# A change to a kernel

A Trainium2 kernel in raw Bass. Each change is traced through the code before it is run; then its result is given, and at the end why.

## The inputs

From the reference program:

~~~python
D_MODEL = 1024
BATCH = 1
SEQ = 1024
DEPTH = 1
NORM_EPS = 1e-6
RWKV_HEAD = 64
RWKV_HEADS = 8
RWKV_DIM = RWKV_HEADS * RWKV_HEAD
DECAY_LORA = 64
ICLR_LORA = 64
GATE_LORA = 160
GN_EPS = 64e-5
MLA_HEADS = 8
Q_LORA = 256
KV_LORA = 128
NOPE_DIM = 64
ROPE_DIM = 32
V_DIM = 64
ROPE_THETA = 10000.0
Q_BLOCK = 128
D_FF = 4 * D_MODEL
RWKV_SIZES = (RWKV_DIM, RWKV_DIM, RWKV_DIM, DECAY_LORA, ICLR_LORA, GATE_LORA)
RWKV_COLS = 3 * RWKV_DIM + DECAY_LORA + ICLR_LORA + GATE_LORA
IN_SIZES = (RWKV_COLS, Q_LORA, KV_LORA, ROPE_DIM, D_MODEL, D_MODEL)
IN_COLS = RWKV_COLS + Q_LORA + KV_LORA + ROPE_DIM + 2 * D_MODEL
kernel_name = 'hybrid_rwkv7_mla_gated_block'
_drawn_inputs = setup_inputs
def setup_inputs(seed: int = 0) -> dict:
    key = jax.random.key(seed)
    ks = jax.random.split(key, 32)
    f32 = jnp.float32
    L = DEPTH
    def nrm(k, shape, scale):
        return jax.random.normal(k, shape, f32) * scale
    def gain(k, shape):
        return 1.0 + 0.05 * jax.random.normal(k, shape, f32)
    return {
        'x': jax.random.normal(ks[0], (BATCH, SEQ, D_MODEL), f32),
        'positions': jnp.broadcast_to(jnp.arange(SEQ, dtype=jnp.int32)[None, :], (BATCH, SEQ)),
        'norm_mix': gain(ks[1], (L, D_MODEL)),
        'w_in': nrm(ks[2], (L, D_MODEL, IN_COLS), D_MODEL ** -0.5),
        'mu_shift': jax.random.uniform(ks[3], (L, RWKV_COLS), f32, 0.0, 1.0),
        'w0': jax.random.uniform(ks[4], (L, RWKV_DIM), f32, -6.0, 1.0),
        'w_up': nrm(ks[5], (L, DECAY_LORA, RWKV_DIM), 0.5 * DECAY_LORA ** -0.5),
        'a0': nrm(ks[6], (L, RWKV_DIM), 0.5),
        'a_up': nrm(ks[7], (L, ICLR_LORA, RWKV_DIM), 0.5 * ICLR_LORA ** -0.5),
        'g_up': nrm(ks[8], (L, GATE_LORA, RWKV_DIM), GATE_LORA ** -0.5),
        'k_k': 0.85 + 0.05 * jax.random.normal(ks[9], (L, RWKV_DIM), f32),
        'k_a': gain(ks[10], (L, RWKV_DIM)),
        'r_k': nrm(ks[11], (L, RWKV_HEADS, RWKV_HEAD), 0.1),
        'ln_w': gain(ks[12], (L, RWKV_DIM)),
        'ln_b': nrm(ks[13], (L, RWKV_DIM), 0.02),
        'w_o_rwkv': nrm(ks[14], (L, RWKV_DIM, D_MODEL), RWKV_DIM ** -0.5),
        'q_norm': gain(ks[15], (L, Q_LORA)),
        'w_uq': nrm(ks[16], (L, Q_LORA, MLA_HEADS * (NOPE_DIM + ROPE_DIM)), Q_LORA ** -0.5),
        'kv_norm': gain(ks[17], (L, KV_LORA)),
        'w_ukv': nrm(ks[18], (L, KV_LORA, MLA_HEADS * (NOPE_DIM + V_DIM)), KV_LORA ** -0.5),
        'w_o_mla': nrm(ks[19], (L, MLA_HEADS * V_DIM, D_MODEL), (MLA_HEADS * V_DIM) ** -0.5),
        'w_out': nrm(ks[20], (L, D_MODEL, D_MODEL), D_MODEL ** -0.5),
        'norm_ffn': gain(ks[21], (L, D_MODEL)),
        'w_ff_up': nrm(ks[22], (L, D_MODEL, D_FF), D_MODEL ** -0.5),
        'w_ff_down': nrm(ks[23], (L, D_FF, D_MODEL), D_FF ** -0.5),
        'norm_final': gain(ks[24], (D_MODEL,)),
    }
def setup_inputs(seed=0):
    import zlib
    import numpy as np
    out = dict(_drawn_inputs(seed))
    spreads = {}
    factors = {'w_up': 7.22,
     'k_k': 29.616,
     'k_a': 3.076,
     'ln_w': 17.054,
     'ln_b': 40.959,
     'q_norm': 8.0,
     'kv_norm': 8.0,
     'norm_ffn': 3.563,
     'r_k': 3.512}
    for name, (base, spread) in spreads.items():
        noise = np.random.default_rng([zlib.crc32(name.encode()), seed]).standard_normal(out[name].shape)
        drawn = base * np.exp(spread * noise) if base else spread * noise
        out[name] = jnp.asarray(drawn.astype(out[name].dtype))
    for name, factor in factors.items():
        out[name] = (out[name] * factor).astype(out[name].dtype)
    return out
~~~

## The kernel

This version passes the check below. Parts that the changes do not touch are left out, as marked.

~~~python
import numpy as np
import concourse.bass as bass
from concourse import mybir
from contextlib import ExitStack
F32, F32R, I32 = mybir.dt.float32, mybir.dt.float32r, mybir.dt.int32
ALU = mybir.AluOpType
ACT = mybir.ActivationFunctionType
AXX = mybir.AxisListType.X
P = 128
T, D, FF = 1024, 1024, 4096
NT, KD, NF = T // P, D // P, FF // P
HALF = 512
NH = 8
# ... lines 14 to 19 left out
QL, KVL, ROPE, NOPE, VD = 256, 128, 32, 64, 64
CC = QL + KVL + ROPE
QH = NOPE + ROPE
# ... lines 23 to 31 left out
SM_SCALE = float(QH) ** -0.5
# ... lines 33 to 84 left out
        self.sem, self.base, self.n = sem, 0, 0
# ... lines 86 to 95 left out
class Again:
    def __init__(self, sem, start):
        self.sem, self.start = sem, start
    def __call__(self, n):
        return self.sem, self.start + n
# ... lines 101 to 137 left out
def program(nc, a, out):
# ... lines 139 to 151 left out
    with ctx:
# ... lines 153 to 168 left out
        uq_raw, ukv_raw = place(187, ("uq_raw", [P, 2, NH * QH], F32), ("ukv_raw", [P, NH * P], F32))
# ... lines 170 to 181 left out
        qT, kT = place(99, ("qT", [P, NH, T], F32), ("kT", [P, NH, T], F32))
# ... lines 183 to 254 left out
        for w, at in (("A11", 179), ("A22", 183), ("A12", 59), ("S3", 63), ("S2", 67), ("S1", 187), ("S4", 191)):
# ... lines 256 to 289 left out
        ps = [ctx.enter_context(nc.psum_tensor(f"bank{i}", [P, 512], F32)) for i in range(8)]
# ... lines 291 to 322 left out
        s_qd = sem("tables_and_qkv_evacuated_dve")
        s_rs = sem("q_rope_summed")
        s_rd = sem("rope_rows_spread")
# ... lines 326 to 339 left out
        s_cst2 = sem("masks_made")
# ... lines 341 to 363 left out
        s_rk = sem("rk_products")
        s_bs = sem("bonus_summed")
        s_ew = sem("rwkv_chunk_ready")
        s_bo = sem("bones_made")
        s_lm = sem("L_products")
        s_lea = sem("L_evacuated_act")
        s_led = sem("L_evacuated_dve")
        s_ls = sem("L_stored")
        s_lp = sem("L_by_problem")
        s_x0 = sem("inverse_identity")
        s_xd = sem("inverse_done")
        s_xst = sem("inverse_stored")
        s_zz = sem("inverse_loaded")
        s_z0z = sem("zz_zeroed")
        s_v = sem("v_reloaded")
        s_ln = sem("ln_loaded")
        s_msk = sem("chunk_masks")
        s_tn = sem("naturals_transposed")
        s_nat = sem("naturals_evacuated")
        s_pr = [sem(f"products_head{h}") for h in range(2)]
        s_m = [sem(f"products_masked_head{h}") for h in range(2)]
        s_ibm = sem("inverse_block_products")
        s_iba = sem("inverse_blocks_evacuated_act")
        s_ibd = sem("inverse_blocks_evacuated_dve")
        s_wm = sem("mv_product")
        s_we = sem("mv_evacuated")
        s_twm = sem("solved_mv_product")
        s_tw = sem("solved_mv_evacuated")
        s_tam = sem("solved_a_product")
        s_tat = sem("solved_a_evacuated")
        s_sbd = sem("state_block_diagonal")
        s_um = sem("u_product")
        s_us = sem("u_ready")
        s_sm = sem("state_product")
        s_st = sem("state_ready")
        s_ym = sem("y_product")
        s_yc = sem("y_centered")
        s_ysq = sem("y_squared")
        s_yv = sem("y_variance")
        s_ysr = sem("y_squares_summed")
        s_yr = sem("y_root")
        s_yn = sem("y_normed")
        s_bv = sem("bonus_made")
        s_pn = sem("y_with_bonus")
        s_ytm = sem("y_transposed")
        s_yt = sem("yT_evacuated")
        s_gup = sem("gup_loaded")
        s_gm = sem("g_product")
        s_ge = sem("g_evacuated")
        s_or = sem("o_reloaded")
        s_yg = sem("yg_product")
        s_po = sem("branches_projected")
        s_mt = sem("merged_sum")
        s_mgh = sem("merged_hi_done")
        s_mgl = sem("merged_lo_done")
        s_hx = sem("x_reloaded")
        s_hm = sem("h_product")
        s_h = sem("h_added")
        s_nf = sem("norm_ffn_then_norm_final_loaded")
        s_f = sem("up_products")
        s_fr = sem("f_relu")
        s_fe = sem("f_squared")
        s_c1 = sem("first_product_copied")
        s_add = sem("f_blocks_added")
        s_xc = sem("f_sums")
        s_acc = sem("down_added")
        s_fin = sem("rows_finished")
        s_fir = sem("final_inverse_roots")
        s_out = sem("out_stored")
        s_hst = Again(s_spo, 16)
        s_bt, s_bn = Again(s_vt, 2), Again(s_vcol, 1)
        s_raw = Again(s_mx, 64)
        s_ts = Again(s_sc, 64)
        s_tp = Again(s_rsum, 2)
        s_ua = [Again(s_x[6 + b], 16) for b in range(2)]
        s_ub = [Again(s_w[b], 224) for b in range(2)]
        s_ws = Again(s_ex, 96)
        s_uph, s_upl = Again(s_uh, 3 + KD), Again(s_ul, 3 + KD)
        s_kept = {1: Again(s_gs[0], 112), 2: Again(s_gs[1], 96), 3: Again(s_spv, 64), 4: Again(s_spg, 16 * G_STORES), 5: Again(s_ls, 192),
                6: Again(s_xst, 32), 7: Again(s_zz, 128)}
# ... lines 444 to 449 stand in the diff
        s_hT, s_hTh, s_hTl = Again(s_tr, 2 * KD), Again(s_hi, 2 * KD), Again(s_lo, 2 * KD)
        dch, ach, pch = Chain(sem("dve_chain")), Chain(sem("act_chain")), Chain(sem("pool_chain"))
        x_d = a["x"][0].rearrange("(i p) d -> i p d", p=P)
        win = a["w_in"][0].rearrange("(k p) n -> p k n", p=P)
        def of_half(x, g):
            return x.rearrange("p (w i) -> p w i", w=2)[:, :, 4 * g:4 * g + 4]
        def c_bank(g, c):
            return ((0, 1, 2), (3, 0, 1))[g][c]
        def uq_parts(dst, src):
            heads = src.rearrange("p (h q) -> p h q", q=QH)
            rope = dst[:, 0:2 * 2 * P].rearrange("p (g w h d) -> p g w h d", g=2, w=2, d=ROPE)
            by_group = heads.rearrange("p (g h) q -> p g h q", g=2)
            half = ROPE // 2
            return [(rope[:, :, 0], by_group[:, :, :, NOPE:QH]),
                    (rope[:, :, 1, :, 0:half], by_group[:, :, :, NOPE + half:QH]),
                    (rope[:, :, 1, :, half:ROPE], by_group[:, :, :, NOPE:NOPE + half]),
                    (dst[:, 2 * 2 * P:].rearrange("p (h c) -> p h c", c=NOPE), heads[:, :, 0:NOPE])]
        def y_bank(i):
            return 6 if i == NT - 1 else 7
        def g_bank(n):
            return (1, 3, 4, 5)[n % 4]
        def yT_bank(i):
            return 7 if i < NT - 4 else 2 * (i % 2)
        def kt(x):
            return x.rearrange("p (k t) -> p k t", t=P)
        def tr_bank(i, w):
            return 4 + 2 * (i % 2) + w
        with nc.Block() as block:
            @block.sync
            def _(sp):
                sp.dma_start(posi[0:NT, :], a["positions"][0].rearrange("(i p) -> i p", p=P)).then_inc(s_pos, 16)
                for i in range(4):
                    sp.dma_start(xt[:, i, :], x_d[i]).then_inc(s_x[i], 16)
                sp.dma_start(wc_raw[:], win[:, :, RWKV_COLS:RWKV_COLS + CC]).then_inc(s_wc, 16)
                sp.wait_ge(s_vec, 1)
                for name, rows, w in VROWS[4:]:
                    r0 = VAT[name]
                    src = a["r_k"][0].rearrange("(r q) k -> r (q k)", r=rows) if name == "r_k" else a[name][0].rearrange("(r w) -> r w", w=P)
                    sp.dma_start(vrow[r0:r0 + rows, 0:w], src).then_inc(s_vec, 16)
                for i in range(4, NT):
                    sp.dma_start(xt[:, i, :], x_d[i]).then_inc(s_x[i], 16)
                sp.dma_start(uq_raw[:], a["w_uq"][0].rearrange("(k p) n -> p k n", p=P)).then_inc(s_u, 16)
                sp.dma_start(ukv_raw[:], a["w_ukv"][0]).then_inc(s_u, 16)
                sp.dma_start(wau[0:64, :], a["w_up"][0]).then_inc(s_wau, 16)
                sp.dma_start(wau[64:128, :], a["a_up"][0]).then_inc(s_wau, 16)
                def load_w(w):
                    kind, n = WINDOWS[w]
                    col = n * P + (GATE0 if kind == "g" else 0)
                    sp.dma_start(w_raw[:, w % 2], win[:, :, col:col + P]).then_inc(s_w[w % 2], 16)
                def store_chunk(w):
                    kind, n = WINDOWS[w]
                    if kind == "g":
                        sp.wait_ge(s_ze, 2 * w + 2)
                        sp.dma_start(gate_dram[n], zbuf[:, w % 2, 1:T + 1]).then_inc(s_gs[w % 2], 16)
                    elif n == NRC - 2:
                        sp.wait_ge(s_zl, 1)
                        sp.dma_start(g_dram[:, 0, :], zhigh[:, w % 2, 1:T + 1].bitcast(F32)).then_inc(s_spg, 16)
                        sp.dma_start(g_dram[:, 1, :], zlow[:].bitcast(F32)).then_inc(s_spg, 16)
                    elif n == NRC - 1:
                        sp.wait_ge(s_zl, 2)
                        for q in range(TAIL_STORES):
                            for m, src in enumerate((zhigh[q * TW:(q + 1) * TW, w % 2, 1:TQ + 1], zlow[q * TW:(q + 1) * TW, 0:TQ])):
                                sp.dma_start(gt_dram[m, :, q * TQ:(q + 1) * TQ], src.bitcast(F32)).then_inc(s_spg, 16)
                    elif 2 * RC <= n < 3 * RC:
                        sp.wait_ge(s_sh, shifted(w))
                        sp.dma_start(v_dram[n - 2 * RC], zdif[:]).then_inc(s_spv, 16)
                def load_v(i0, i1):
                    for c in range(RC):
                        sp.dma_start(vT[:, i0:i1, c, :], v_dram[c].rearrange("p (i t) -> p i t", t=P)[:, i0:i1, :]).then_inc(s_v, 16)
                sp.wait_ge(s_wc, 16)
                sp.wait_ge(s_tr, 2 * KD)
                sp.dma_start(ew_raw[:], win[:, :, GATE0:GATE0 + P]).then_inc(s_wc, 16)
                sp.wait_ge(s_ce, NT + 2)
                sp.dma_start(gate_dram[0], ez[:]).then_inc(s_eg, 16)
                sp.wait_ge(s_kr, 3)
                sp.wait_ge(s_ct, TABLES + 8)
                sp.dma_start(kT[NOPE:QH, 1:NH, :], kT[NOPE:QH, 0:1, :].to_broadcast([ROPE, NH - 1, T])).then_inc(s_rd, 16)
                sp.wait_ge(s_eg, 16)
                for k in range(4):
                    g, j = k // 2, k % 2
                    sp.wait_ge(s_rs, k + 1)
                    for h in range(4):
                        sp.dma_start(qT[NOPE:QH, 4 * j + h, g * HALF:(g + 1) * HALF],
# ... lines 533 to 698 left out
                load_a(0)
                load_a(1)
                for i in range(NT - 1):
                    store_h(i)
                sp.wait_ge(s_hm, 2 * NT)
                load_b(0)
                load_b(1)
                store_h(NT - 1)
                load_a(2)
                store_f11(0)
                store_f11(1)
                for g in range(1, NG + 1):
                    if g == NG - 1:
                        load_step(0)
                        load_step(1)
                    if 2 <= g + 1 < NG:
                        load_b(g + 1)
                    if g + 2 < NG:
                        load_a(g + 2)
                    if g == NG:
                        load_step(2)
                        load_step(3)
                    store_sum(6, g - 1)
                    store_f22(g - 1)
                    store_sum(1, g - 1)
                    store_sum(2, g - 1)
                    store_sum(5, g - 1)
                    store_sum(7, g - 1)
                    if g + 1 < NG:
                        store_f11(g + 1)
                sp.wait_ge(s_f, len(UP_ORDER))
                sp.wait_ge(*s_hst(16 * NT))
                for s in range(4, ND):
                    load_step(s)
                    if 4 <= s < 4 + NT:
                        if s == 8:
                            sp.wait_ge(*s_hl(16 * 4))
                        sp.dma_start(hacc[:, s - 4, :], h_dram[s - 4]).then_inc(s_hl.sem, 16)
                    if s == 4 + NT:
                        sp.wait_ge(s_add, 7 * NG)
                        sp.dma_start(nfin[:], a["norm_final"].rearrange("(o n) -> o n", o=1).partition_broadcast(P)).then_inc(s_nf, 16)
                out_d = out[0].rearrange("(i p) d -> i p d", p=P)
                for i in range(NT):
                    for h in range(2 if i == NT - 1 else 1):
                        sl = slice(h * HALF, (h + 1) * HALF) if i == NT - 1 else slice(0, D)
                        sp.wait_ge(s_fin, i + h + 1)
                        sp.dma_start(out_d[i][:, sl], hacc[:, i, sl]).then_inc(s_out, 16)
                sp.wait_ge(s_out, 16 * (NT + 1))
            @block.gpsimd
            def _(pool):
                pch(pool, nc.gpsimd.memset(small[:, 250:251], NORM_EPS))
                pch(pool, nc.gpsimd.memset(ident[:], 0.0))
                nc.gpsimd.affine_select(out=ident[:], in_=ident[:], compare_op=ALU.not_equal, fill=1.0, base=0,
                                        pattern=[[-1, P]], channel_multiplier=1).then_inc(s_const, 1)
                for j in range(ROPE // 2):
                    ins = nc.gpsimd.memset(invf[:, j:j + 1], float(INV_FREQ[j]))
                ins.then_inc(s_const, 1)
                pch(pool, nc.gpsimd.memset(cneg[:], 0.0))
                nc.gpsimd.affine_select(out=cneg[:], in_=cneg[:], compare_op=ALU.is_ge, fill=NEG, base=0,
                                        pattern=[[-1, P]], channel_multiplier=1).then_inc(s_cst2, 1)
                def rotate(x1, x2, o1, o2, cos, sin, t):
                    nc.gpsimd.tensor_tensor(t[0], x1, cos, ALU.mult)
                    nc.gpsimd.tensor_tensor(t[1], x2, sin, ALU.mult)
                    nc.gpsimd.tensor_tensor(t[2], x2, cos, ALU.mult)
                    pch(pool, nc.gpsimd.tensor_tensor(t[3], x1, sin, ALU.mult))
                    nc.gpsimd.tensor_tensor(o1, t[0], t[1], ALU.subtract)
                    return nc.gpsimd.tensor_tensor(o2, t[2], t[3], ALU.add)
                pool.wait_ge(s_sin, 4)
                pool.wait_ge(s_wcl, KD)
                nc.gpsimd.tensor_scalar(cosn[:], cosv[:].unsqueeze(2).to_broadcast([P, NT, NH, 16]), 1.0, 0.0, ALU.mult, ALU.add)
                for w, sign in enumerate((-1.0, 1.0)):
                    ins = nc.gpsimd.tensor_scalar(sinn[:, :, :, w, :], sinv[:].unsqueeze(2).to_broadcast([P, NT, NH // 2, 16]),
                                                  sign, 0.0, ALU.mult, ALU.add)
                ins.then_inc(s_tb, 1)
                pool.wait_ge(s_ce, NT)
                flat = [rope_t[:, j, :, :] for j in range(4)]
                rotate(cnat[:, :, QL + KVL:QL + KVL + 16], cnat[:, :, QL + KVL + 16:CC], kr[:, :, 0:16], kr[:, :, 16:32],
                       cosv[:], sinv[:], flat).then_inc(s_kr, 1)
                pool.wait_ge(s_kr, 1)
                for k in range(4):
# ... lines 779 to 786 stand in the diff
                pool.wait_ge(s_bo, 2)
                nc.gpsimd.memset(bones[64:128, 64:128], 1.0).then_inc(s_bo, 1)
                pool.wait_ge(s_bo, 3)
                nc.gpsimd.memset(bsel[:], 0.0).then_inc(s_bo, 1)
                pool.wait_ge(s_bo, 4)
                nc.gpsimd.memset(bsel[0:64, BL:BL + 1], 1.0).then_inc(s_bo, 1)
                nc.gpsimd.memset(bsel[64:128, BL + 1:BL + 2], 1.0).then_inc(s_bo, 1)
                pool.wait_ge(s_bo, 6)
                pool.wait_ge(s_pv, NT * NH // 2)
                nc.gpsimd.memset(zbuf[:, :, 0:1], 0.0).then_inc(s_z0, 1)
                nc.gpsimd.memset(edec[:, :, 0:1], 1.0).then_inc(s_z0, 1)
                pool.wait_ge(s_pre, 4 * RC)
                pch(pool, nc.gpsimd.memset(cmask[:, 1, :], 1.0))
                for w, base in ((0, -1), (1, 0)):
                    pch(pool, nc.gpsimd.affine_select(out=cmask[:, 1, w * P:(w + 1) * P], in_=cmask[:, 1, w * P:(w + 1) * P],
                                                      compare_op=ALU.is_ge, fill=0.0, base=base, pattern=[[1, P]],
                                                      channel_multiplier=-1))
                for r in (0, CH):
                    for w, kind in enumerate((1, 0, 1)):
                        ins = nc.gpsimd.tensor_scalar(cm3[r:r + CH, w * CH:(w + 1) * CH], cmask[r:r + CH, 1, kind * P + r:kind * P + r + CH],
                                                      1.0, 0.0, ALU.mult, ALU.add)
                        if (r, w) != (CH, 2):
                            pch(pool, ins)
                ins.then_inc(s_msk, 1)
                pool.wait_ge(s_msk, 1)
                pool.wait_ge(s_ew, RC)
                pch(pool, nc.gpsimd.memset(xs[:], 0.0))
                nc.gpsimd.memset(xs[:].rearrange("p b s t -> p b (s t)")[:, :, 0:BL * BL:BL + 1], 1.0).then_inc(s_x0, 1)
                pool.wait_ge(s_x0, 1)
                pool.wait_ge(s_xst, 32)
                nc.gpsimd.memset(tt[:], 0.0).then_inc(s_z0z, 1)
                nc.gpsimd.memset(xg[:], 0.0).then_inc(s_z0z, 1)
                pool.wait_ge(s_z0z, 2)
                pool.wait_ge(s_pj, 2 * NW)
                pch(pool, nc.gpsimd.memset(statebd[:], 0.0))
                nc.gpsimd.memset(state[:, 0], 0.0).then_inc(s_st, 1)
                pool.wait_ge(s_st, 1)
                pool.wait_ge(s_ln, 32)
                pool.wait_ge(s_ls, 48 * RC)
                pool.wait_ge(*s_bn(1))
                def bonus(i):
                    return bonus_last[:, i - (NT - 2), :] if i >= NT - 2 else bonus_odd[:] if i % 2 else rope_t[:].rearrange("p a h j -> p (a h j)")
                def spread_state(k):
                    pool.wait_ge(s_st, k + 1)
                    if k >= 4:
                        pool.wait_ge(s_ym, (k - 4) // 2 + 1)
                    for h in range(2):
                        r = slice(64 * h, 64 * h + 64)
                        ins = nc.gpsimd.tensor_scalar(statebd[r, k % 4, :, r], state[r, k % 2, :, :], 1.0, 0.0, ALU.mult, ALU.add)
                        if h == 0:
                            pch(pool, ins)
                    ins.then_inc(s_sbd, 1)
                    pool.wait_ge(s_sbd, k)
                def make_bonus(i):
                    pool.wait_ge(s_nat, RC * (i + 1))
                    heads = bonus(i).rearrange("p (c h v) -> p c h v", h=2, v=RH)
                    values = nat[:, i % 3, :, 3, :].rearrange("p c (h v) -> p c h v", v=RH)
                    ins = nc.gpsimd.tensor_tensor(heads, values, sbon[:, i].unsqueeze(3).to_broadcast([P, RC, 2, RH]), ALU.mult)
                    ins.then_inc(s_nv, 1)
                    pool.wait_ge(s_nv, i + 1)
                    nc.gpsimd.tensor_tensor(bonus(i), bonus(i), lnb[:], ALU.add).then_inc(s_bv, 1)
                    pool.wait_ge(s_bv, i + 1)
                def finish_y(i):
                    y = yc[:, i % 3, :]
                    pool.wait_ge(s_yn, i + 1)
                    pch(pool, nc.gpsimd.tensor_tensor(y, y, lnw[:], ALU.mult))
                    nc.gpsimd.tensor_tensor(y, y, bonus(i), ALU.add).then_inc(s_pn, 1)
                    pool.wait_ge(s_pn, i + 1)
                for i in range(NT):
                    if 1 <= i < NT - 1:
                        make_bonus(i - 1)
                    spread_state(2 * i + 1)
                    if i == NT - 1:
                        pool.wait_ge(s_nat, RC * NT)
                        for h in range(2):
                            pool.wait_ge(s_m[h], 2 * NT)
                        make_bonus(NT - 2)
                    if i >= 2:
                        finish_y(i - 2)
                    if i == NT - 1:
# ... lines 867 to 882 left out
            def _(act):
# ... lines 884 to 978 left out
                for g in range(2):
                    act.wait_ge(s_ct, TABLES + 3 + g + 1)
                    nc.scalar.activation(kT[NOPE:QH, 0, g * HALF:(g + 1) * HALF], ps[4 + g][0:ROPE, :], ACT.Copy).then_inc(s_kr, 1)
                cT_high(1)
                act.wait_ge(s_eg, 16)
                for n, (kind, g, j) in enumerate(OUTS):
                    if kind in "qk":
                        act.wait_ge(s_qp, n + 1)
                        nc.scalar.activation((qT if kind == "q" else kT)[0:NOPE, 2 * j, g * HALF:(g + 1) * HALF],
# ... lines 988 to 1001 left out
                for u in range(NT * NH):
# ... lines 1003 to 1012 left out
                    b0 = 2 * (u % 2)
                    n0 = min(n, 512)
                    nc.scalar.activation(pexp[:, u % 2, 0:n0], ps[b0][:, 0:n0], ACT.Exp, bias=sc, scale=SM_SCALE,
                                         accum_out=psums[:, 0, u:u + 1]).then_inc(s_ex, 1)
                    if n > 512:
                        nc.scalar.activation(pexp[:, u % 2, 512:n], ps[b0 + 1][:, 0:n - 512], ACT.Exp, bias=sc, scale=SM_SCALE,
# ... lines 1019 to 1473 left out
            def _(dve):
# ... lines 1475 to 1593 left out
                for n, (kind, g, j) in enumerate(OUTS):
# ... lines 1595 to 1598 left out
                    if kind == "x":
                        if 2 * g + j:
                            dve.wait_ge(s_rs, 2 * g + j)
# ... lines 1602 to 1606 left out
                    else:
                        nc.vector.tensor_copy((qT if kind == "q" else kT)[0:NOPE, 2 * j + 1, sl], bank[NOPE:P, :]).then_inc(s_qd, 1)
                def row_max(u):
                    i = u // NH
                    dve.wait_ge(s_sc, u + 1)
                    if u == 0:
                        dve.wait_ge(s_cst2, 1)
                    if u >= 2:
                        dve.wait_ge(s_ex, ex_of(u - 2) + halves(u - 2))
                    b0, n = 2 * (u % 2), (i + 1) * P
                    db = ps[b0 + i // 4][:, (i % 4) * P:(i % 4 + 1) * P]
                    dch(dve, nc.vector.tensor_tensor(db, db, cneg[:], ALU.add))
                    m = 160 + 4 * (u % 2)
                    if n <= 512:
                        dch(dve, nc.vector.tensor_reduce(small[:, m:m + 1], ps[b0][:, 0:n], AXX, ALU.max, negate=True))
                    else:
                        dch(dve, nc.vector.tensor_reduce(small[:, m + 1:m + 2], ps[b0][:], AXX, ALU.max, negate=True))
                        dch(dve, nc.vector.tensor_reduce(small[:, m + 2:m + 3], ps[b0 + 1][:, 0:n - 512], AXX, ALU.max, negate=True))
# ... lines 1625 to 2261 left out
            def _(pe):
# ... lines 2263 to 2302 left out
                        elif c:
                            pe.wait_ge(s_ctl, c)
                        else:
                            pe.wait_ge(s_qd, TABLES)
                        for j in range(4):
                            ins = nc.tensor.transpose(ps[c_bank(g, c)][:, j * P:(j + 1) * P],
                                                      cnat[:, 4 * g + j, c * P:(c + 1) * P], ident[:])
                        ins.then_inc(s_ct, 1)
                def first_gate(g):
                    pe.wait_ge(s_wcl, KD + 1)
                    for k in range(KD):
                        for m, (st, mv) in enumerate(((ew_hi, uT[0]), (ew_lo, uT[0]), (ew_hi, uT[1]))):
                            ins = nc.tensor.matmul(ps[6 + g][:], st[:, k, :], mv[:, k, g * HALF:(g + 1) * HALF],
                                                   start=(k == 0 and m == 0), stop=(k == KD - 1 and m == 2))
                    ins.then_inc(s_cp, 1)
                def transpose_kr():
                    pe.wait_ge(s_kr, 1)
                    pe.wait_ge(s_ce, NT)
                    for g in range(2):
                        for j in range(4):
                            ins = nc.tensor.transpose(ps[4 + g][0:ROPE, j * P:(j + 1) * P], kr[:, 4 * g + j, :], ident[:])
                        ins.then_inc(s_ct, 1)
                def project(n):
                    kind, g, j = OUTS[n]
                    bank = ps[BANKS[n % 8]]
                    if n >= 8:
                        pe.wait_ge(s_qa, evacuated_act(n - 8))
                        pe.wait_ge(s_qd, evacuated_dve(n - 8))
                    elif n in (1, 2):
                        pe.wait_ge(s_ce, NT + n)
                    elif n in (3, 4):
                        pe.wait_ge(s_kr, n - 1)
                    pe.wait_ge(s_ctl, 3 if g == 0 and n < 5 else 4 if n == 5 else 5 if n == 6 else 6)
                    if kind == "v":
                        tok = slice(j * P, (j + 1) * P)
                        terms = [(st[:, 2, tok], mv[:, 1, :]) for st, mv in ((cT[0], ukv_hi), (cT[1], ukv_hi), (cT[0], ukv_lo))]
                    elif kind == "k":
                        pe.wait_ge(s_ul, 3)
                        terms = [(st[:, 0, j * P:(j + 1) * P], mv[:, 2, g * HALF:(g + 1) * HALF])
                                 for st, mv in ((ukv_hi, cT[0]), (ukv_lo, cT[0]), (ukv_hi, cT[1]))]
                    else:
                        pe.wait_ge(s_ul, 2)
                        col = {"x": 2 * j * P, "rot": (2 * j + 1) * P, "q": (4 + j) * P}[kind]
                        terms = [(st[:, k, col:col + P], mv[:, k, g * HALF:(g + 1) * HALF]) for k in range(2)
                                 for st, mv in ((uq_hi, cT[0]), (uq_lo, cT[0]), (uq_hi, cT[1]))]
                    for m, (st, mv) in enumerate(terms):
                        ins = nc.tensor.matmul(bank[:], st, mv, start=(m == 0), stop=(m == len(terms) - 1))
                    ins.then_inc(s_qp, 1)
                for n in range(4):
                    transpose_x(n)
                for n in range(4, KD):
                    project_c(0, n - 4, n - 3)
                    transpose_x(n)
                project_c(0, 4)
                project_c(1)
                project_c(2, 0, 4)
                for n in range(KD, KD + 4):
                    transpose_x(n)
                project_c(2, 4)
                project_c(3, 0, 2)
                for n in range(KD + 4, 2 * KD):
                    transpose_x(n)
                project_c(3, 2)
                pe.wait_ge(s_lo, 2 * KD)
                project_c(4)
                project_c(5)
                tables()
                project_c(6)
                transpose_c(0)
                project_c(7)
                first_gate(0)
                first_gate(1)
                transpose_kr()
                transpose_c(1)
                for n in range(len(OUTS)):
                    project(n)
                def scores(u):
                    i, h = u // NH, u % NH
                    n, b0 = (i + 1) * P, 2 * (u % 2)
                    if u >= 2:
# ... lines 2383 to 2390 stand in the diff
                    for g in range(groups(u)):
                        pe.wait_ge(s_ex, ex_of(u) + g + 1)
                        if g == 0 and u >= 1:
                            pe.wait_ge(s_pe0, u)
                        if g == 1 and second_of(u):
                            pe.wait_ge(s_pe1, second_of(u))
                        for b in range(4 * g, min(i + 1, 4 * g + 4)):
                            ins = nc.tensor.transpose(ps[4 if g == 0 else 7][:, (b % 4) * P:(b % 4 + 1) * P],
                                                      pexp[:, u % 2, b * P:(b + 1) * P], ident[:])
                        ins.then_inc(s_pt, 1)
                def values(n):
                    u = 2 * n
                    i, c = n // (NH // 2), n % (NH // 2)
                    pe.wait_ge(s_pe0, u + 2)
                    if c == 0 and i >= 2:
                        pe.wait_ge(s_ote, i - 1)
                    for b in range(i + 1):
                        if b == 4:
                            pe.wait_ge(s_pe1, second_of(u + 1) + 1)
                        for h in range(2):
                            ins = nc.tensor.matmul(ps[5 + i % 2][64 * h:64 * h + 64, c * P:(c + 1) * P],
                                                   vm[:, b, (2 * c + h) * VD:(2 * c + h + 1) * VD], pT[:, (u + h) % 4, b, :],
                                                   start=(b == 0), stop=(b == i))
                    ins.then_inc(s_pv, 1)
                def fill(bank, g, j0, j1):
                    for j in range(j0, j1):
                        k = j // 3
                        st, mv = ((fw_hi, uT[0]), (fw_lo, uT[0]), (fw_hi, uT[1]))[j % 3]
                        ins = nc.tensor.matmul(ps[bank][:], st[:, k, :], mv[:, k, g * HALF:(g + 1) * HALF],
                                               start=(j == 0), stop=(j == 3 * KD - 1))
                    if j1 == 3 * KD:
                        ins.then_inc(s_cp, 1)
# ... lines 2423 to 2428 stand in the diff
                        scores(u + 1)
                    if u >= 3 and u % 2 == 1:
                        values((u - 3) // 2)
                    if u < FILL_UNITS:
                        if u == 0:
                            pe.wait_ge(s_wcl, KD + 2)
                        g, j = 2 * u // FILL_UNITS, 6 * KD // FILL_UNITS * (u % (FILL_UNITS // 2))
                        fill(1 + 2 * g, g, j, j + 6 * KD // FILL_UNITS)
                    transpose_probs(u)
                    if u == 4 * NH - 2:
                        pe.wait_ge(s_ce, NT + 4)
                n = NT * NH // 2 - 1
                pe.wait_ge(s_wcl, KD + 3)
                fill(2, 0, 0, 6)
                values(n)
                pe.wait_ge(s_pe0, NT * NH)
                pe.wait_ge(s_rsum, 1)
                nc.tensor.transpose(ps[4][0:NT * NH, 0:P], psums[:, 0, :], ident[:]).then_inc(s_rtr, 1)
                fill(2, 0, 6, 3 * KD)
                fill(3, 1, 0, 3 * KD)
                def tail_chunk(w):
                    slot = w % 2
                    pe.wait_ge(s_wl, w + 1)
                    pe.wait_ge(s_ze, 2 * (w - 2) + 2)
                    for k in range(KD):
                        for m in range(2):
                            for q in range(TAIL_STORES):
                                t0 = max(q * TQ - 2, 0)
                                ins = nc.tensor.matmul(ps[2 * slot][q * TW:(q + 1) * TW, t0 - q * TQ + 2:TQ + 2], w_raw[:, slot, k, 0:TW],
                                                       uT[m].bitcast(F32)[:, k, t0:(q + 1) * TQ], start=(k == 0 and m == 0),
                                                       stop=(k == KD - 1 and m == 1))
                    ins.then_inc(s_pj, 2)
                def half_chunk(w, g):
                    if w == TAIL:
                        if g == 0:
                            tail_chunk(w)
                        return
                    slot = w % 2
                    if g == 0:
                        pe.wait_ge(s_wl, w + 1)
                    if w >= 2:
                        pe.wait_ge(s_ze, 2 * (w - 2) + g + 1)
                    elif w == 1:
                        pe.wait_ge(s_ce, NT + 4 + g + 1)
                    for k in range(KD):
                        for m, (st, mv) in enumerate(((w_hi, uT[0]), (w_lo, uT[0]), (w_hi, uT[1]))):
                            ins = nc.tensor.matmul(ps[2 * slot + g][:], st[:, slot, k, :], mv[:, k, g * HALF:(g + 1) * HALF],
                                                   start=(k == 0 and m == 0), stop=(k == KD - 1 and m == 2))
                    ins.then_inc(s_pj, 1)
                def pre(c):
                    if c == 0:
                        pe.wait_ge(s_wau, 32)
                        pe.wait_ge(s_zs, 1)
                    else:
                        pe.wait_ge(s_rc, 2 * c)
                        pe.wait_ge(s_lea, 2 * (c - 1))
                        pe.wait_ge(s_led, 2 * (c - 1))
                    for r, b0 in ((0, 4), (64, 6)):
                        for g in range(2):
                            nc.tensor.matmul(ps[b0 + g][:], wau[r:r + 64, c * P:(c + 1) * P], zw[r:r + 64, g * HALF:(g + 1) * HALF],
                                             start=True, stop=True).then_inc(s_pre, 1)
                def k_squares(c):
                    pe.wait_ge(s_sq, c + 1)
                    for g in range(2):
                        nc.tensor.matmul(ps[4 + g][:], bones[:], rn[:, g * HALF:(g + 1) * HALF],
                                         start=True, stop=True).then_inc(s_sq2, 1)
                def bonus_sums(c):
                    pe.wait_ge(s_rk, c + 1)
                    if c:
                        pe.wait_ge(s_lea, 2 * c)
                        pe.wait_ge(s_led, 2 * c)
                    if c + 1 < RC:
                        pe.wait_ge(s_sg, 4 * (c + 1) + 3)
                    for q in range(T // TQ):
                        ins = nc.tensor.matmul(ps[6][q * BL:(q + 1) * BL, 0:TQ], bsel[:, BL - 2 * c:2 * BL - 2 * c],
                                               kk[:, q * TQ:(q + 1) * TQ], start=True, stop=True)
                    ins.then_inc(s_bs, 1)
                def transpose_bonus():
                    pe.wait_ge(s_ew, RC)
                    for j in range(2):
# ... lines 2509 to 2932 left out
~~~

## The check

Each version is built for the chip and then run in the instruction-level simulator with its race detector on. The run must end, and the outputs must be finite and agree with the reference within bounds. A version can fail by a data race, a semaphore race, a deadlock, NaN or inf, wrong values, a read of memory that it has not written, or a refusal by the build. The simulator fills memory that was never written with NaN and refuses most reads of bytes that still belong to an earlier tile.

## Change 1, to the kernel above

~~~diff
--- before.py
+++ after.py
@@ -444,6 +444,7 @@
         s_ld = [Again(s_x[b], 160) for b in range(2)]
         s_hx01 = (Again(s_or, 16), Again(s_ln, 32))
         s_ys = Again(s_pt, 96)
+        s_pad = Again(s_cst2, 1)
         s_dh, s_dl = Again(s_pe0, 64), Again(s_pv, 32)
         s_dp = Again(s_qp, 32)
         s_hl = Again(s_v, 128)
@@ -779,8 +780,14 @@
                     g, j = k // 2, k % 2
                     pool.wait_ge(s_qd, evacuated_dve(OUTS.index(("rot", g, j))))
                     if k == 2:
+                        pool.wait_ge(s_rs, 2)
+                        nc.gpsimd.memset(qT[QH:P, :, :], 0.0).then_inc(s_pad.sem, 1)
+                        pool.wait_ge(*s_pad(1))
                         pool.wait_ge(s_rd, 16 * (1 + 2 * 4))
                     nc.gpsimd.tensor_tensor(qr[:, j, :], rp_cos[:], rp_sin[:], ALU.add).then_inc(s_rs, 1)
+                pool.wait_ge(s_rs, 4)
+                nc.gpsimd.memset(kT[QH:P, :, :], 0.0).then_inc(s_pad.sem, 1)
+                pool.wait_ge(*s_pad(2))
                 nc.gpsimd.memset(bones[:], 0.0).then_inc(s_bo, 1)
                 pool.wait_ge(s_bo, 1)
                 nc.gpsimd.memset(bones[0:64, 0:64], 1.0).then_inc(s_bo, 1)
@@ -2383,8 +2390,8 @@
                         pe.wait_ge(s_ex, ex_of(u - 2) + halves(u - 2))
                     for g in range(halves(u)):
                         w = min(n - 512 * g, 512)
-                        ins = nc.tensor.matmul(ps[b0 + g][:, 0:w], qT[0:QH, h, i * P:(i + 1) * P],
-                                               kT[0:QH, h, 512 * g:512 * g + w], start=True, stop=True)
+                        ins = nc.tensor.matmul(ps[b0 + g][:, 0:w], qT[:, h, i * P:(i + 1) * P],
+                                               kT[:, h, 512 * g:512 * g + w], start=True, stop=True)
                     ins.then_inc(s_sc, 1)
                 def transpose_probs(u):
                     i = u // NH
@@ -2423,6 +2430,7 @@
                 pe.wait_ge(s_qa, evacuated_act(len(OUTS) - 1))
                 pe.wait_ge(s_qd, evacuated_dve(len(OUTS) - 1))
                 pe.wait_ge(s_rd, 16 * (1 + 16))
+                pe.wait_ge(*s_pad(2))
                 scores(0)
                 for u in range(NT * NH):
                     if u + 1 < NT * NH:
~~~

### Trace

1. The hunks in order.
 - Hunk 1 adds `s_pad = Again(s_cst2, 1)`, so `s_pad(n)` waits on `s_cst2` for 1 + n.
 - Hunk 2 adds Pool memsets of rows 96..127 of `qT` (at k == 2) and `kT` (after the loop), with waits on `s_rs` and `s_pad`.
 - Hunk 3 widens both operands of the score matmul from rows 0..95 to 0..127. The output stays `ps[b0 + g]`.
 - Hunk 4 adds a PE wait for `s_pad(2)` before `scores(0)`.

2. Semaphore counts. `s_cst2` goes to 1 at the `cneg` affine_select, to 2 at the `qT` memset and to 3 at the `kT` memset. `s_pad(1)` is a wait for 2 and `s_pad(2)` a wait for 3. Could an increment arrive out of turn? The second memset is issued only after `pool.wait_ge(*s_pad(1))`. A value of 2 needs both the affine_select and the first memset, and 3 needs all three. The printed older wait, `dve.wait_ge(s_cst2, 1)` in `row_max(0)`, follows `s_sc` 1, which follows PE's wait for 3. That count closes.

3. Deadlock. At k == 2 Pool waits for `s_rs` 2, supplied by its own k = 0 and k = 1 adds. It then does the memset, waits for 2 on `s_cst2`, and waits for `s_rd` 144. That last wait needs SP's kT broadcast and the eight DMAs of k = 0 and k = 1, which of the `s_rs` counts need only 1 and 2. The k == 2 and k == 3 adds give `s_rs` 3 and 4. Pool then waits for 4, clears `kT` and waits for 3. None of these waits needs a score. PE's older wait `s_rd` 272 already needs `s_rs` 4, so the new PE wait closes no cycle.

4. Legality. Each memset is fp32 SBUF work on Pool over 32 partitions from 96, with 8 × 1024 elements per partition, reaching no PSUM. The matmul contracts 128 partitions, both operands start at partition 0, and the moving width is at most 512. The Trainium skill's tensor engine page allows a 128-row array with 512 moving columns, and its PSUM page one bank per output. `ps[b0 + g][:, 0:w]` is unchanged, so no new bank is touched.

5. Values. For unit 0 the product adds 32 terms 0 × 0. For unit 63, h = 7 and i = 7, the slices `qT[:, 7, 896:1024]` and `kT[:, 7, 0:512]` and `[512:1024]` are inside the cleared `[:, :, :]`. Are rows 0..95 disturbed? ACT and DVE write `[0:NOPE]` = 0..63 and the DMAs write `[NOPE:QH]` = 64..95, both disjoint from 96..127. A stale NaN there would poison the sum, but both operands are cleared and ordered by `pe.wait_ge(*s_pad(2))`.

6. Earlier tenants of the kT bytes. SP waits for `s_ct` TABLES + 8 before broadcasting into heads 1..7, a hint that older data in that range is still read by transposes. Does the Pool memset also follow them? Pool waited for `s_qd` of the last rot block. DVE takes it after `s_qp`, which PE raises in `project`, after `transpose_c(1)`; the skill says matmuls complete in program order. Pool also waited for `s_rd` 144, whose DMAs come after SP's `s_eg` wait. The kT memset is therefore well covered.

7. Earlier tenants of the qT bytes. SP waits for `s_eg` 16 before its qT DMAs, and ACT before its q and k evacuations. `s_eg` is the completion of `gate_dram[0]` from `ez`, so `ez` may share qT bytes. Rows 96..127 of `ez` would be read by that store too. The new memset precedes `s_rd` 144, so that route to `s_eg` does not cover it. What else does? The wait `s_qd` for rot (1, 0) follows PE's projection of that index. With n >= 8, PE waits for `s_qa` of `n - 8`, which follows ACT's `s_eg` wait only if ACT has evacuated a q or k by then. DVE may also wait for `s_eg` itself.

8. What is known of that index. `project` asks only `s_ctl` 3, 4 and 5 up to n = 6, suggesting that early outputs are of group 0 and that (1, 0) comes later. The order of `OUTS`, the place of `ez` and DVE lines 1595 to 1598 are left out, so this stays a possible race and not a shown one.

9. Tenants during attention. The scores read rows 96..127 until unit 63. No printed writer touches those bytes meanwhile, and rows 0..95 at the same byte columns had to stay whole as well.

10. Weighing. Counts, cycle, operand rules and values close. The riskiest access is the memset of `qT[QH:P]` against an older reader of those bytes. Its printed guard is the `s_qd` wait at k == 2, which is strong against PE and DVE but only probable against the `ez` store. The forecast is a pass, with a data race as the main alternative.

Verdict before the run: it passes the check (chance of passing: 70 in 100).

### Result

The version passed the check.

## Why change 1 passed

A near version failed with a data race:

~~~text
RaceCondition: Serialization hazard (Pool instruction with Q7 core 0 writing SBUF partitions 96-111 then Pool instruction with Q7 core 6 writing SBUF partitions 96-111): the earlier instruction is Pool instruction #38 and engine Pool is only synchronized with Pool instructions through #37 when the current instruction issues; two Q7 cores both reading, or both writing, the same 16 SBUF partitions at the same time can corrupt data and hang the Pool engine (seen on trn2 hardware). Make the Pool engine wait for the earlier instruction's completion before it issues the current one.
Earlier instruction:
[cut]
~~~

From that version to this one:

~~~diff
--- before.py
+++ after.py
@@ -781,8 +781,12 @@
                     pool.wait_ge(s_qd, evacuated_dve(OUTS.index(("rot", g, j))))
                     if k == 2:
+                        pool.wait_ge(s_rs, 2)
                         nc.gpsimd.memset(qT[QH:P, :, :], 0.0).then_inc(s_pad.sem, 1)
+                        pool.wait_ge(*s_pad(1))
                         pool.wait_ge(s_rd, 16 * (1 + 2 * 4))
                     nc.gpsimd.tensor_tensor(qr[:, j, :], rp_cos[:], rp_sin[:], ALU.add).then_inc(s_rs, 1)
+                pool.wait_ge(s_rs, 4)
                 nc.gpsimd.memset(kT[QH:P, :, :], 0.0).then_inc(s_pad.sem, 1)
+                pool.wait_ge(*s_pad(2))
                 nc.gpsimd.memset(bones[:], 0.0).then_inc(s_bo, 1)
                 pool.wait_ge(s_bo, 1)
~~~

The weakest place is the pairing of a 32-partition Pool memset with full-height Pool work beside it. `qT[QH:P, :, :]` starts at partition 96, so its core 0 writes 96-111, while in an instruction over all partitions core 6 does. The Trainium skill's GPSIMD page says that consecutive Pool instructions are no barrier between cores. The message supplies the deciding rule: two cores writing the same 16 partitions must be kept apart by a wait for the earlier instruction's completion.

In the near version the likely pair is the `qT` memset and the `k == 2` add into `qr[:, j, :]`. The wait `s_rd` 144 needs DMAs gated by `s_rs` 2, so it proves the `k == 1` add done but says nothing of the memset after it. That fits "only synchronized with Pool instructions through #37", with the memset as #38. The line `pool.wait_ge(*s_pad(1))` closes it.

The same hazard stands around `kT[QH:P, :, :]`: `pool.wait_ge(s_rs, 4)` orders it after the last add and `pool.wait_ge(*s_pad(2))` before `bones[:]`. A version lacking only those was not run. `pool.wait_ge(s_rs, 2)` guards the memset against the `k == 1` add; whether `s_qd` already did depends on left-out lines.

On a chip. No chip run of this version is shown, and a pass in the simulator leaves that open.

The trace in hindsight. The forecast was right, but by a wrong cause: no step tests a memset against its Pool neighbours. Step 2 quotes `pool.wait_ge(*s_pad(1))` only for counting, and step 10 names the old `ez` reader as the riskiest access.

Step 6 is false where it says "`s_rd` 144, whose DMAs come after SP's `s_eg` wait": 144 is nine DMAs, and the first, the `kT` broadcast, is issued before `sp.wait_ge(s_eg, 16)`; the eight `qT` ones come after. Its conclusion needs only those eight. Step 5 is false where it gives ACT only rows 0..63: ACT also writes `kT[NOPE:QH, 0, g * HALF:(g + 1) * HALF]`, rows 64..95, which are still disjoint from 96..127.

Steps 6, 7 and 8 rested on left-out DVE lines, the order of `OUTS` and a guess that `ez` shares bytes. The pass shows that the detector found no such race; it does not show which line orders the pair.

To carry over. When a Pool instruction starting at a partition other than 0 is put beside full-height Pool instructions, map each Q7 core from each operand's start, and look for a completion wait on both sides of the new instruction.
